# A change to a kernel

A Trainium2 kernel in raw Bass. Each change is traced through the code before it is run; then its result is given, and at the end why.

## The inputs

From the reference program:

~~~python
D_MODEL = 1024
BATCH = 1
SEQ = 256
DEPTH = 2
HEAD_DIM = 64
Q_BLOCK = 128
GLA_HEADS = 4
GLA_DK = 64
GLA_DV = 128
GLA_GATE_RANK = 16
GLA_GATE_TAU = 16.0
GLA_CHUNK = 64
DSA_HEADS = 8
IDX_HEADS = 8
IDX_DIM = 64
DSA_TOPK_MAX = 256
FOX_HEADS = 8
FORGET_BIAS_MEAN = 2.0
DIL_HEADS = 8
DIL_PATTERNS = ((128, 1), (512, 4), (2048, 16))
REL_BUCKETS = 32
REL_MAX_DIST = 2048
REL_HEADS = 8
D_FF = 2816
N_EXPERTS = 8
TOP_K = 2
D_FF_EXPERT = 3584
ALPHA = (2 * DEPTH) ** 0.25
BETA = (8 * DEPTH) ** -0.25
LN_EPS = 1e-5
AB_SPLITS = (GLA_HEADS * GLA_DK, GLA_HEADS * GLA_DK, GLA_HEADS * GLA_DV, GLA_HEADS * GLA_DV, GLA_GATE_RANK,
             DSA_HEADS * HEAD_DIM, DSA_HEADS * HEAD_DIM, DSA_HEADS * HEAD_DIM,
             IDX_HEADS * IDX_DIM, IDX_DIM, IDX_HEADS)
CD_SPLITS = (FOX_HEADS * HEAD_DIM, FOX_HEADS * HEAD_DIM, FOX_HEADS * HEAD_DIM, FOX_HEADS,
             DIL_HEADS * HEAD_DIM, DIL_HEADS * HEAD_DIM, DIL_HEADS * HEAD_DIM)
W_AB = sum(AB_SPLITS)
def setup_inputs(seed=0):
    out = dict(first_inputs(seed))
    for name, value in second_inputs(seed + 1).items():
        if name != "x":
            out[name + "_2"] = value
    return out
def setup_inputs(seed=0):
    import zlib
    import numpy as np
    out = dict(_drawn_inputs(seed))
    spreads = {}
    factors = {'b_gate_a': 4.054,
     'g_norm_a': 8.0,
     'b_forget': 33.664,
     'mix_norm_g_2': 5.167,
     'conv_b_2': 9.813,
     'conv_ln_g_2': 18.81,
     'conv_ln_b_2': 19.562,
     'ffn_norm_g_2': 3.972,
     'final_norm_g_2': 7.738}
    for name, (base, spread) in spreads.items():
        noise = np.random.default_rng([zlib.crc32(name.encode()), seed]).standard_normal(out[name].shape)
        drawn = base * np.exp(spread * noise) if base else spread * noise
        out[name] = jnp.asarray(drawn.astype(out[name].dtype))
    for name, factor in factors.items():
        out[name] = (out[name] * factor).astype(out[name].dtype)
    return out
~~~

## The kernel

This version passes the check below. Parts that the changes do not touch are left out, as marked.

~~~python
import concourse.bass as bass
from concourse import mybir
from contextlib import ExitStack
F32 = mybir.dt.float32
F32R = mybir.dt.float32r
I32 = mybir.dt.int32
U32 = mybir.dt.uint32
ALU = mybir.AluOpType
ACT = mybir.ActivationFunctionType
AX = mybir.AxisListType
P = 128
T = 256
TT = T // P
D = 1024
KT = D // P
H = 8
HD = 64
# ... lines 18 to 27 left out
REL = 384
CONV = 31
# ... lines 30 to 35 left out
NARROW = 168
# ... lines 37 to 45 left out
    return up_unit(c + 1) if c < NCH_M - 1 else L_BODY - 5
SILU_AT = [up_unit(c) + 1 + AHEAD for c in range(NCH_M)]
GATE_AT = [up_unit(c) + 3 + AHEAD for c in range(NCH_M)]
COPY_AT = [turn_unit(c) + AHEAD + (c < NCH_M - 1) for c in range(NCH_M)]
ADDED_AT = [5, 5, 6, 6]
# ... lines 51 to 62 stand in the diff
          mix_norm_g_2, w_in_2, rel_bias_2, conv_w_2, conv_b_2, conv_ln_g_2, conv_ln_b_2, w_out_2,
          ffn_norm_g_2, w_gate_2, w_up_2, w_down_2, final_norm_g_2,
          c_ident, c_cum, c_causal, c_iota, c_onehot, c_rowadd, c_rowsel, out):
    ctx = ExitStack()
    with ctx:
        def sb(name, shape, dt=F32):
            return ctx.enter_context(nc.sbuf_tensor(name, shape, dt))
        def sem(name):
            return ctx.enter_context(nc.semaphore(name))
# ... lines 72 to 76 left out
        xTh = sb("xTh", [P, KT, T], F32R)
        xTl = sb("xTl", [P, KT, T], F32R)
        wnh = sb("wnh", [P, KT * NARROW], F32R)
        wnl = sb("wnl", [P, KT * NARROW], F32R)
        lnw = sb("lnw", [P, 2, D])
        y = sb("y", [P, TT, D])
        ident = sb("ident", [P, P])
        cum = sb("cum", [P, TT, T])
        causal = sb("causal", [P, T])
# ... lines 86 to 88 left out
        bias = sb("bias", [P, H, T])
        bforget = sb("bforget", [8, 1])
        gnorm = sb("gnorm", [P, P])
        cw = sb("cw", [P, 4, 32])
        third_low_at = nc.sbuf_base
        tq = sb("tq", [P, 4, T])
        nr = sb("nr", [P, TT, 512])
        wl3 = nc.alloc_sbuf_tensor_at("wl3", [P, UW], F32R, offset=third_low_at)
        tk = sb("tk", [P, 4, T])
        nv = sb("nv", [P, TT, 512])
        ta = sb("ta", [P, 4, T])
        tb = sb("tb", [P, 4, T])
        nw = sb("nw", [P, TT, 512])
# ... lines 102 to 107 left out
        lg = sb("lg", [P, 2, 512])
        third_at = nc.sbuf_base
        pr = sb("pr", [P, 2, 512])
        pT = sb("pT", [P, 2, 512])
# ... lines 112 to 124 left out
        psum = ctx.enter_context(nc.psum_tensor("psum", [P, 8, 512], F32))
        bank = [psum[:, i, :] for i in range(8)]
        def pair_banks(i, n):
            return psum[:, 2 * (i % 2):2 * (i % 2) + 2, 0:n]
        rel_dram = nc.dram_tensor("rel_scratch", (3, P, H, REL), F32, kind="Internal").ap()
# ... lines 130 to 137 left out
        nvf = nv.rearrange("p t n -> p (t n)")
        gko = nvf[:, 0:768].rearrange("p (c t) -> p c t", c=2)
        wnraw = yf[:, 0:KT * NARROW]
        def early(w):
            return w[:, 0:KT * 152].rearrange("p (k n) -> p k n", k=KT)
# ... lines 143 to 148 stand in the diff
        convg = score.rearrange("p t n -> p (t n)")
        convb = gnat.rearrange("p t n -> p (t n)")
        mixg = lg.rearrange("p a n -> p (a n)")
        hs = tk[:, 0:2, :]
        hn = tk[:, 2:4, :]
        mTh, mTl = (w[:, 0:8 * P].rearrange("p (c f t) -> p c f t", c=2, f=4) for w in (wnh, wnl))
        mh = tk.rearrange("p c t -> p (c t)")[:, 0:FM]
# ... lines 156 to 160 left out
        negmax = small[:, 0:4]
        rsum = small[:, 8:40]
        rinv = small[:, 240:256]
# ... lines 164 to 177 left out
        lf = small[:, 192:208]
# ... lines 179 to 184 left out
        nfT = gnat[0:8, 0, :]
# ... lines 186 to 197 left out
        late_in = sem("late_constants")
        rel_out = sem("rel_rows_out")
        rel_in = [sem(f"rel_bias_in_{i}") for i in range(3)]
# ... lines 201 to 204 left out
        step_done = sem("step_done")
        step_evac = sem("step_copied")
# ... lines 207 to 211 left out
        ls_b = sem("log_sigmoid_ready")
# ... lines 213 to 220 left out
        a_scores = sem("scores_ready")
        a_max = sem("max_ready")
        a_exp = sem("probs_ready")
        a_tr = sem("probs_transposed")
# ... lines 225 to 231 stand in the diff
        x_ready = sem("norm_ready")
        sums_first = sem("sums_first_tile_ready")
        rs_ask = sem("variance_ready")
        rs_got = sem("rstd_ready")
# ... lines 236 to 267 left out
        conv_in = sem("conv_in_ready")
        conv_done = sem("conv_done")
# ... lines 270 to 300 left out
            def at(self, s, n, more=0, rounds=0):
                self.s, self.n, self.more, self.rounds = s, n, more, rounds
        upad = gA[:, :, 0:CONV - 1 + T]
# ... lines 304 to 385 left out
        def _(pe):
            halves = Split()
            steps = [0]
            trs = [0]
            fresh = []
            sums = [0]
            freed = []
            def first_of(ins):
                if freed:
                    ins.then_inc(freed.pop(), 1)
            def split_unit(form):
                u_, loads, i, n = halves.place()
                pe.wait_ge(taken[halves.s][u_], loads)
                w_h, w_l = upper_half[i], lower_half[i]
                if form == "cols":
                    return (w_h.rearrange("p (k n) -> p k n", k=KT), w_l.rearrange("p (k n) -> p k n", k=KT))
                return (w_h.rearrange("p (k n) -> p k n", k=2), w_l.rearrange("p (k n) -> p k n", k=2))
            def split_done():
                freed.append(split_used[halves.s])
            def thirds(o, ws, xs, first, final, turned=False):
                a, b_ = (ws, xs) if not turned else (xs, ws)
                last = pe.matmul(o, a[0], b_[0], start=first, stop=False)
                first_of(last)
                pe.matmul(o, a[0], b_[1], start=False, stop=False)
                return pe.matmul(o, a[1], b_[0], start=False, stop=final)
            def step_bank():
                j = steps[0]
                steps[0] += 1
# ... lines 414 to 423 stand in the diff
                        last = thirds(ps[:, c * T:(c + 1) * T], (h_[:, k, n], l_[:, k, n]), (xTh[:, k, :], xTl[:, k, :]),
# ... lines 425 to 434 stand in the diff
                                      k == 0, k == KT - 1, turned=True)
                last.then_inc(step_done, 1)
                split_done()
            def narrow(part, c0, n):
                ps = step_bank()
                for k in range(KT):
# ... lines 441 to 443 left out
                last.then_inc(step_done, 1)
                pe.wait_ge(step_evac, steps[0])
                ps = step_bank()
                for t in range(TT):
                    last = pe.transpose(ps[:, t * n:(t + 1) * n], nt[0:n, t * P:(t + 1) * P], ident[0:n, 0:n])
                last.then_inc(step_done, 1)
            def transposes(src, n=None, ks=range(KT)):
                for t in range(TT):
                    if n == 0:
                        pe.wait_ge(x_in_sem[t], 16)
                    elif n is not None:
                        pe.wait_ge(x_ready if t else x_half, n)
                    for k in ks:
                        last = pe.transpose(bank[k // 2][:, (k % 2) * T + t * P:(k % 2) * T + (t + 1) * P],
                                            src[:, t, k * P:(k + 1) * P], ident[:, :])
                        first_of(last)
                        if t == 1 and k % 2 == 1:
                            last.then_inc(tr_done, 1)
                fresh.append((trs[0], ks))
                trs[0] += len(ks) // 2
            def need(k):
                if fresh and k % 2 == 0:
                    before, ks = fresh[0]
# ... lines 467 to 469 left out
            def attention(a, q, k, v, between=None, masked=False, forget=False):
                def scores(g):
                    i = g - 8 * a
                    t, hp, n = i // 4, i % 4, P * (i // 4 + 1)
                    if g >= 2:
                        pe.wait_ge(a_max, g - 1)
                    for hh in range(2):
                        rows = slice(HD * hh, HD * hh + HD)
# ... lines 478 to 488 left out
                def turn(g):
                    t = (g - 8 * a) // 4
                    pe.wait_ge(a_exp, g + 1)
                    if g >= 2:
                        pe.wait_ge(a_pT, g - 1)
# ... lines 494 to 499 left out
                    last.then_inc(a_tr, 1)
                def values(g):
                    i = g - 8 * a
                    t, hp = i // 4, i % 4
                    pe.wait_ge(a_pT, g + 1)
                    if hp == 0 and a > 0:
                        pe.wait_ge(a_done, 2 * (a - 1) + t + 1)
# ... lines 507 to 512 left out
                    last.then_inc(a_pv, 1)
                for g in range(8 * a, 8 * a + 10):
                    if g < 8 * a + 8:
                        scores(g)
                    if g == 8 * a + 1 and between is not None:
                        between()
                        pe.wait_ge(step_evac, steps[0])
                    if 8 * a < g <= 8 * a + 8:
# ... lines 521 to 526 stand in the diff
                    h_, l_ = split_unit("rows")
                    for kk, t in ([(kk, t) for kk in range(2) for t in range(TT)] if j < 3 else
                                  [(kk, t) for t in range(TT) for kk in range(2)]):
                        k = 2 * j + kk
                        if t == 0:
                            need(k)
                        m = slice(t * P, (t + 1) * P)
                        for n in range(2):
                            c = slice(n * 512, (n + 1) * 512)
                            last = thirds(bank[4 + 2 * t + n][:, :], (h_[:, kk, c], l_[:, kk, c]),
                                          (xTh[:, k, m], xTl[:, k, m]), k == 0, k == KT - 1, turned=True)
                        if k == KT - 1:
                            last.then_inc(sums_done if t else sums_first, 1)
                    split_done()
                sums[0] += 3 in js
            def up(s, ft, shift=0):
                for w in range(2):
                    h_, l_ = split_unit("cols")
                    for f in range(2):
                        ps = bank[(ft + f) % 4]
# ... lines 547 to 556 left out
            def down(s, c, first, final, shift=0):
                h_, l_ = split_unit("rows")
# ... lines 559 to 612 left out
            for i in range(8):
# ... lines 614 to 618 left out
                for hh in range(2):
                    rows = slice(HD * hh, HD * hh + HD)
# ... lines 621 to 626 left out
            ps = step_bank()
# ... lines 628 to 655 left out
            pe.wait_ge(step_evac, 14)
# ... lines 657 to 664 left out
            def values_projected():
# ... lines 666 to 670 left out
            pe.wait_ge(step_evac, steps[0])
            pe.wait_ge(mask_ready, 1)
            attention(0, tq, tk, nv, values_projected_0, masked=True)
            pe.wait_ge(a_done, 2)
            transposes(u)
            out_projection()
            transposes(x, 1)
# ... lines 678 to 703 stand in the diff
            pe.wait_ge(route_ready, 1)
            ps = step_bank()
            pe.matmul(ps[:, 0:8], cum[:, 0, 0:P], chosen[:, 0:8], start=True, stop=True)
            pe.matmul(ps[:, 8:16], cum[:, 0, P:T], chosen[:, 0:8], start=True, stop=False)
            pe.matmul(ps[:, 8:16], cum[:, 1, P:T], chosen[:, 8:16], start=False, stop=True)
            pe.matmul(ps[0:1, 16:24], ones[:, 0:1], chosen[:, 0:8], start=True, stop=False)
            pe.matmul(ps[0:1, 16:24], ones[:, 0:1], chosen[:, 8:16], start=False, stop=True).then_inc(step_done, 1)
# ... lines 711 to 726 left out
            pe.wait_ge(step_evac, steps[0])
# ... lines 728 to 735 left out
            def expert_up(c, w, j, e):
                if c >= 1 and j == 0:
                    pe.wait_ge(m_gate if w else m_silu, e * NCH_M + c)
                h_, l_ = unit("wide")
# ... lines 740 to 757 left out
            def expert_down(c, e):
                for j in range(2):
                    h_, l_ = unit("rows")
# ... lines 761 to 810 left out
            pe.wait_ge(late_in, 80)
            for i in range(4):
                if i == 0:
                    ps = step_bank()
                last = pe.transpose(ps[:, i * 32:(i + 1) * 32], convw[:, i * P:(i + 1) * P], ident[0:32, 0:32])
            last.then_inc(step_done, 1)
            halves.at(0, LENGTHS[0], trips * L_BODY, trips * (L_BODY // UNITS))
            for _ in range(AHEAD):
                proj_transposed()
            halves.at(1, 0)
            for _ in range(5):
# ... lines 822 to 828 stand in the diff
                    last = pe.transpose(ps[:, c * P:(c + 1) * P], ta[:, c, t * P:(t + 1) * P], ident[:, :])
                last.then_inc(step_done, 1)
            pe.wait_ge(a_done, 8)
            transposes(u, ks=range(4))
            out_projection(range(2))
            pe.wait_ge(conv_out, 2)
            transposes(u, ks=range(4, KT))
# ... lines 836 to 839 left out
        def _(act):
            steps = [0]
            trs = [0]
            chain = [0]
            def link(ins):
                chain[0] += 1
                ins.then_inc(a_chain, 1)
                act.wait_ge(a_chain, chain[0])
            def load(dst, src):
                act.dma_start(dst, src).then_inc(consts_in, 16)
            halves = Split()
            def upper(after=None, count=0):
                u_, loads, i, n = halves.place()
                s_ = halves.s
                act.wait_ge(landed[s_][u_], loads * 16)
                if after is not None:
                    act.wait_ge(after, count)
                elif not isinstance(n, int) or n >= 2:
                    act.wait_ge(split_used[s_], n - 1)
                act.activation(upper_half[i], ring[:, u_, :], ACT.Copy).then_inc(hi_ready[s_], 1)
            def copy_transposed(gs=range(4)):
                for g in gs:
                    trs[0] += 1
                    act.wait_ge(tr_done, trs[0])
                    act.activation(xTh[:, 2 * g:2 * g + 2, :], bank[g].rearrange("p (k t) -> p k t", k=2),
                                   ACT.Copy).then_inc(tr_evac, 1)
# ... lines 866 to 870 left out
            def copy_step(dst, func=ACT.Copy, scale=1.0):
                act.activation(dst, step_out().rearrange("p (k t) -> p k t", k=2), func,
                               scale=scale).then_inc(step_evac, 1)
            def log_sigmoid_parts(ps, z, a):
# ... lines 875 to 878 left out
                act.activation(a, a, ACT.Ln, bias=1.0).then_inc(ls_a, 1)
            def attention(a, between=None):
                def exps(g):
                    t, hp, n = (g - 8 * a) // 4, (g - 8 * a) % 4, P * ((g - 8 * a) // 4 + 1)
                    act.wait_ge(a_max, g + 1)
                    if g >= 2:
                        act.wait_ge(a_tr, g - 1)
                    for hh in range(2):
                        col = (a % 2) * 16 + t * 8 + 2 * hp + hh
                        last = act.activation(pr[:, g % 2, hh * T:hh * T + n], lg[:, g % 2, hh * T:hh * T + n],
                                              ACT.Exp, bias=negmax[:, 2 * (g % 2) + hh:2 * (g % 2) + hh + 1],
                                              accum_out=rsum[:, col:col + 1])
                    last.then_inc(a_exp, 1)
                def copy(g):
                    t = (g - 8 * a) // 4
                    act.wait_ge(a_tr, g + 1)
                    if g >= 2:
                        act.wait_ge(a_pv, g - 1)
                    dst = pT[:, g % 2, :].rearrange("p (h s t) -> p h s t", h=2, s=2)[:, :, 0:t + 1, :]
                    src = bank[6 + g % 2].rearrange("p (h s t) -> p h s t", h=2, s=2)[:, :, 0:t + 1, :]
                    act.activation(dst, src, ACT.Copy).then_inc(a_pT, 1)
                if a >= 2:
                    act.wait_ge(a_done, 2 * (a - 1))
                for g in range(8 * a, 8 * a + 9):
                    if g < 8 * a + 8:
                        exps(g)
                    if g == 8 * a + 1 and between is not None:
# ... lines 906 to 911 stand in the diff
                ft = 2 * c
                for f in range(2):
                    act.wait_ge(up_done[s], ft + f + 1 + shift)
                    if ft + f >= 2:
                        act.wait_ge(gated[s], ft + f - 1 + shift)
                    act.activation(hs[:, f, :], bank[(ft + f) % 4][:, 0:T], ACT.Silu).then_inc(silu_done[s], 1)
                upper()
                for f in range(2):
# ... lines 920 to 922 left out
                    act.activation(hTh[:, c % 2, f, :], hn[:, f, :], ACT.Copy).then_inc(h_high[s], 1)
# ... lines 924 to 980 left out
            for c in range(2):
# ... lines 982 to 984 left out
                for j in range(4):
# ... lines 986 to 989 left out
                    if j > 0:
# ... lines 991 to 993 left out
                        last = act.activation(gko[:, c, o:o + 64 * j], gT[:, c, 0:64 * j], ACT.Exp,
                                              bias=gT[:, c, b_:b_ + 1], scale=-1.0)
# ... lines 996 to 1006 left out
            def copies(*dsts):
                for dst in dsts:
                    copy_step(dst)
                    upper()
# ... lines 1011 to 1013 left out
            upper()
            upper()
            upper()
            upper(sums_done, 1)
            copy_transposed()
            ffn(0)
            copy_transposed()
# ... lines 1021 to 1039 stand in the diff
            copy_transposed()
            act.activation(nt[0:8, :], step_out()[0:8, 0:T], ACT.Copy).then_inc(step_evac, 1)
            act.activation(rl, step_out()[:, 0:16], ACT.Copy).then_inc(step_evac, 1)
            act.wait_ge(gate_ask, 1)
            act.activation(e2[:, 2:4], e2[:, 0:2], ACT.Exp).then_inc(gate_got, 1)
            ps = step_out()
            link(act.activation(slot, ps[:, 0:16], ACT.Copy))
            act.activation(counts[0:1, :], ps[0:1, 16:24], ACT.Copy).then_inc(step_evac, 1)
            def gathered(n):
                for i in range(2):
                    act.wait_ge(xe_done, n * 2 + (i - 1))
                    act.activation(xTh[:, 4 * i:4 * i + 4, 0:P], bank[6 + i].rearrange("p (k t) -> p k t", k=4),
                                   ACT.Copy).then_inc(xe_ready, 1)
            def turned(n):
                act.wait_ge(pt_done, n)
                act.activation(dispT[:, :], bank[6][:, 0:T], ACT.Copy)
                act.activation(slotg[:, :], bank[7][:, 0:1], ACT.Copy).then_inc(pt_ready, 1)
# ... lines 1057 to 1130 left out
        def _(dve):
            chain = [0]
            norms = [0]
            def link(ins):
                chain[0] += 1
                ins.then_inc(v_chain, 1)
                dve.wait_ge(v_chain, chain[0])
# ... lines 1138 to 1145 left out
            def lower():
                u_, _, i, n = halves.place()
                s_ = halves.s
                dve.wait_ge(hi_ready[s_], n + 1)
                dve.tensor_tensor(lower_half[i], ring[:, u_, :], upper_half[i].bitcast(F32), ALU.subtract)\
                   .then_inc(taken[s_][u_], 1)
            trs = [0]
            def lower_transposed(gs=range(4)):
                for g in gs:
                    trs[0] += 1
                    dve.wait_ge(tr_evac, trs[0])
                    k = slice(2 * g, 2 * g + 2)
                    dve.tensor_tensor(xTl[:, k, :], bank[g].rearrange("p (k t) -> p k t", k=2),
                                      xTh[:, k, :].bitcast(F32), ALU.subtract).then_inc(tr_low, 1)
# ... lines 1160 to 1206 left out
            def rms_norm(dst, n_sq, signals, *sums):
# ... lines 1208 to 1219 left out
                for t in range(TT):
                    dve.wait_ge(rs_got, asked[t])
                    dve.scalar_tensor_tensor(dst[:, t, :], x[:, t, :], rstd[:, t:t + 1], w,
                                             ALU.mult, ALU.mult).then_inc(signals[t], 1)
            def pairs(ap, n):
                return ap.rearrange("p (h s) -> p h s", h=2)[:, :, 0:n]
            def attention(a, add, v_off, between=None, taps=0):
                for g in range(8 * a, 8 * a + 8):
                    if g == 8 * a + 2 and between is not None:
                        between()
                    t, hp, n = (g - 8 * a) // 4, (g - 8 * a) % 4, P * ((g - 8 * a) // 4 + 1)
                    dve.wait_ge(a_scores, g + 1)
                    if g >= 2:
                        dve.wait_ge(a_exp, g - 1)
                    link(dve.tensor_tensor(pairs(lg[:, g % 2, :], n), pair_banks(g, n),
                                           add(hp, T - n), ALU.add))
                    dve.tensor_reduce(negmax[:, 2 * (g % 2):2 * (g % 2) + 2], pairs(lg[:, g % 2, :], n),
                                      AX.X, ALU.max, negate=True).then_inc(a_max, 1)
                    for _ in range(taps):
                        next_tap()
                for t in range(TT):
                    dve.wait_ge(a_pv, 8 * a + 4 * (t + 1))
                    r0 = (a % 2) * 16 + t * 8
                    link(dve.reciprocal(rinv[:, t * 8:t * 8 + 8], rsum[:, r0:r0 + 8]))
                    dve.tensor_tensor(u[:, t, v_off:v_off + 512].rearrange("p (h d) -> p h d", h=8),
# ... lines 1245 to 1250 stand in the diff
                for _ in range(before):
                    lower()
                ft = 2 * c
                for f in range(2):
# ... lines 1255 to 1288 left out
            for i in range(8):
                t, hp, n = i // 4, i % 4, P * (i // 4 + 1)
# ... lines 1291 to 1354 left out
            def two_units():
                lower()
                lower()
            two_units()
            dve.wait_ge(rel_in[0], 16)
# ... lines 1360 to 1363 left out
            layer_norm(y, sums_done, 1)
            lower_transposed()
            lower()
            ffn(0)
            layer_norm(y, down_done[0], NCH_D)
            lower_transposed()
# ... lines 1370 to 1382 stand in the diff
            lower()
            dve.wait_ge(step_evac, STEPS_ROUTER)
            tiles = [slice(8 * t, 8 * t + 8) for t in range(TT)]
            def both(step):
                for t, s8 in enumerate(tiles):
# ... lines 1388 to 1391 left out
            dve.tensor_tensor(e2[:, 0:2], best[:, 1:16:8], best[:, 0:16:8], ALU.subtract).then_inc(gate_ask, 1)
# ... lines 1393 to 1395 left out
            dve.tensor_tensor(chosen, oh1, oh2, ALU.add).then_inc(route_ready, 1)
# ... lines 1397 to 1407 left out
            dve.wait_ge(step_evac, STEPS_ROUTER + 1)
# ... lines 1409 to 1451 left out
            def expert_out(n):
                dve.tensor_scalar(y[:, 0, 512:1024], bank[5][:, :], slotg[:, 0:1], None, ALU.mult).then_inc(ye_ready, 1)
            assert halves.n == LENGTHS[0] + AHEAD
            with dve.Fori(0, trips) as e:
# ... lines 1456 to 1458 left out
                for p in range(AHEAD, L_BODY + AHEAD):
# ... lines 1460 to 1472 left out
                    lower()
            dve.wait_ge(unit_used, trips * L_BODY + 1)
            expert_out(trips)
            for i in range(4):
                scatter_add(trips, i)
            halves.at(1, 0)
# ... lines 1479 to 1495 stand in the diff
                        last = dve.scalar_tensor_tensor(ta[:, c, :], upad[:, c, j:j + T], cw[:, c, j:j + 1], ta[:, c, :],
                                                        ALU.mult, ALU.add)
                link(last)
            while taps[0] < CONV - 16:
# ... lines 1500 to 1502 left out
            dve.wait_ge(rel_in[2], 16)
            attention(3, relative(), 0, two_units, taps=2)
            assert taps[0] == CONV
            dve.nop().then_inc(conv_done, 1)
            lower_transposed(range(2))
            dve.wait_ge(step_evac, STEPS_CONV)
            dve.wait_ge(late_in, 80)
            moments(lambda t: nr[:, t, :], range(TT), 512)
            for t in range(TT):
                link(dve.scalar_tensor_tensor(nr[:, t, :], nr[:, t, :], mv[:, 2 * t:2 * t + 1], convg,
                                              ALU.subtract, ALU.mult))
                dve.scalar_tensor_tensor(nr[:, t, :], nr[:, t, :], rstd[:, t:t + 1], convb,
                                         ALU.mult, ALU.add).then_inc(conv_n, 1)
# ... lines 1516 to 1525 left out
        def _(pool):
# ... lines 1527 to 1531 left out
            def bias_table(i):
                src = bass.AP(rel_dram.tensor, i * P * H * REL + P - 1, [[H * REL - 1, P], [REL, H], [1, T]])
# ... lines 1534 to 1544 left out
            def lower(s_, n):
                halves.at(s_, n)
                u_, _, i, n = halves.place()
                pool.wait_ge(hi_ready[s_], n + 1)
                pool.tensor_tensor(lower_half[i], ring[:, u_, :], upper_half[i].bitcast(F32), ALU.subtract)\
                    .then_inc(taken[s_][u_], 1)
            def link(ins):
                chain[0] += 1
                ins.then_inc(g_chain, 1)
                pool.wait_ge(g_chain, chain[0])
# ... lines 1555 to 1557 left out
            for i in range(3):
                pool.wait_ge(step_evac, 7 + i)
                pool.dma_start(rel_dram[i].rearrange("t h j -> h t j"),
                               relrow[:, i, :].unsqueeze(1).broadcast_to([H, P, REL])).then_inc(rel_out, 16)
# ... lines 1562 to 1565 left out
            pool.wait_ge(a_done, 2)
# ... lines 1567 to 1570 left out
            pool.dma_start(rowsel[:, :, :], c_rowsel).then_inc(late_in, 16)
# ... lines 1572 to 1574 left out
            pool.wait_ge(a_done, 6)
            bias_table(2)
            pool.wait_ge(late_in, 16)
            pool.dma_start(convw[0:31, :], conv_w_2[0]).then_inc(late_in, 16)
            pool.dma_start(convw[31:32, :], conv_b_2).then_inc(late_in, 16)
            pool.dma_start(convg[:, :], conv_ln_g_2.broadcast_to([P, 512])).then_inc(late_in, 16)
            pool.dma_start(convb[:, :], conv_ln_b_2.broadcast_to([P, 512])).then_inc(late_in, 16)
            lower(0, LENGTHS[0])
            rstd_tiles()
            weights(3, (ln_g[1, 1:2, :], ln_b[1, 1:2, :]))
            pool.dma_start(mixg, mix_norm_g_2.broadcast_to([P, D])).then_inc(ln_in, 16)
# ... lines 1586 to 1604 stand in the diff
            weights(6, (final_norm_g_2.rearrange("(a d) -> a d", a=1),))
            rstd_tiles()
def constants():
    import numpy as np
    t = np.arange(T)
    cum = (t[:, None] <= t[None, :]).astype(np.float32).reshape(TT, P, T).transpose(1, 0, 2)
# ... lines 1611 to 1621 left out
    rowsel = np.zeros((8, 8, P), np.float32)
    for h in range(8):
        rowsel[h, h] = 1
# ... lines 1625 to 1651 left out
~~~

## The check

Each version is built for the chip and then run in the instruction-level simulator with its race detector on. The run must end, and the outputs must be finite and agree with the reference within bounds. A version can fail by a data race, a semaphore race, a deadlock, NaN or inf, wrong values, a read of memory that it has not written, or a refusal by the build. The simulator fills memory that was never written with NaN and refuses most reads of bytes that still belong to an earlier tile.

## Change 1, to the kernel above

~~~diff
--- before.py
+++ after.py
@@ -51,12 +51,22 @@
 TURNED_AT = 9
 DISPATCH_AT = 16
 GATHERED_AT = up_unit(NCH_M - 1) + 4 + AHEAD
+CD_SCORES = [0, 1, 2, 3, 4, 5, 6, 7, 10, 11, 12, 13, 16, 16, 17, 18]
+CD_TURNED = [2, 3, 4, 5, 6, 7, 8, 9, 12, 13, 14, 15, 17, 18, 19, 20]
+CD_VALUES = [3, 4, 5, 6, 7, 8, 9, 10, 13, 14, 15, 16, 18, 19, 20, 21]
+CD_OUT_TURNED = [9, 15, 20, 22]
+CD_FIRST = 8
+def at(places, gap):
+    return [s for s, p in enumerate(places) if p == gap]
+def step_of(g):
+    t = g // 2 % 2
+    return g // 4, t, 2 * (g // 4 % 2) + g % 2, P * (t + 1)
 AB = dict(qa=0, ka=256, va=512, ra=1024, ga=1536, qb=1552, kb=2064, vb=2576, qi=3088, ki=3600, wi=3664)
 CD = dict(qc=0, kc=512, vc=1024, fc=1536, qd=1544, kd=2056, vd=2568)
 B2 = dict(q=0, k=512, v=1024, a=1536, g=2048)
 AB_ORDER = [AB["qi"], AB["qi"] + 256, AB["qa"], AB["ka"], AB["va"], AB["va"] + 256, AB["ra"], AB["ra"] + 256,
             AB["qb"], AB["qb"] + 256, AB["kb"], AB["kb"] + 256, AB["vb"], AB["vb"] + 256]
-CD_ORDER = [CD[n] + 256 * i for n in ("qc", "kc", "vc", "qd", "kd", "vd") for i in range(2)]
+CD_ORDER = [CD[n + h] + 256 * i for h in "cd" for i in range(2) for n in "qkv"]
 B2_ORDER = [B2[n] + 256 * i for n in ("a", "g", "q", "k", "v") for i in range(2)]
 def build(nc, x_in, ln_g, ln_b, rel_table, w_in_ab, w_gate_a, b_gate_a, g_norm_a, w_out_ab, w_in_cd,
           b_forget, w_out_cd, w1_dense, w3_dense, w2_dense, w_router, w1_moe, w3_moe, w2_moe,
@@ -143,6 +153,7 @@
         def later(w):
             return w[:, KT * 152:KT * NARROW].rearrange("p (k n) -> p k n", k=KT)
         hTh, hTl = (w[:, 0:4 * T].rearrange("p (c f t) -> p c f t", c=2, f=2) for w in (wnh, wnl))
+        uTh, uTl = (w[:, 0:4 * T].rearrange("p (k t) -> p k t", k=4) for w in (wnh, wnl))
         gaf = gA.rearrange("p h n -> p (h n)")
         rowsel = gaf[0:8, 0:8 * P].rearrange("p (h t) -> p h t", h=8)
         convw = gT.rearrange("p c t -> p (c t)")[0:32, :]
@@ -225,7 +236,9 @@
         a_pT = sem("probs_copied")
         a_pv = sem("probs_used")
         a_done = sem("heads_normed")
-        mix_done = sem("mixer_out_ready")
+        o_turned = sem("mixer_out_transposed")
+        o_high = sem("mixer_out_upper")
+        o_low = sem("mixer_out_lower")
         sums_done = sem("sums_ready")
         sums_evac = sem("sums_copied")
         x_half = sem("norm_first_tile_ready")
@@ -414,10 +427,12 @@
                 if j >= 2:
                     pe.wait_ge(step_evac, j - 1)
                 return bank[6 + j % 2]
-            def proj_transposed():
+            def proj_transposed(middle=None):
                 ps = step_bank()
                 h_, l_ = split_unit("cols")
                 for c in range(2):
+                    if c == 1 and middle is not None:
+                        middle()
                     n = slice(c * P, (c + 1) * P)
                     for k in range(KT):
                         need(k)
@@ -425,10 +440,12 @@
                                       k == 0, k == KT - 1)
                 last.then_inc(step_done, 1)
                 split_done()
-            def proj_natural():
+            def proj_natural(middle=None):
                 ps = step_bank()
                 h_, l_ = split_unit("cols")
                 for t in range(TT):
+                    if t == 1 and middle is not None:
+                        middle()
                     m = slice(t * P, (t + 1) * P)
                     for k in range(KT):
                         last = thirds(ps[:, t * 256:(t + 1) * 256], (h_[:, k, :], l_[:, k, :]), (xTh[:, k, m], xTl[:, k, m]),
@@ -521,6 +538,72 @@
                         turn(g - 1)
                     if g >= 8 * a + 2:
                         values(g - 2)
+            projected = {}
+            def group_scores(g, q, k, forget=False):
+                G, t, hp, n = step_of(g)
+                if g % 4 == 0:
+                    pe.wait_ge(step_evac, projected["k", G])
+                if g >= 2:
+                    pe.wait_ge(a_max, g - 1)
+                for hh in range(2):
+                    rows = slice(HD * hh, HD * hh + HD)
+                    o = bank[g % 2][:, hh * T:hh * T + n]
+                    last = pe.matmul(o, q[rows, hp, t * P:(t + 1) * P], k[rows, hp, 0:n], start=True, stop=not forget)
+                    first_of(last)
+                    if forget:
+                        last = pe.matmul(o, rowsel[:, 2 * hp + hh, :], nfT[:, 0:n], start=False, stop=True)
+                last.then_inc(a_scores, 1)
+            def group_turn(g, to, before):
+                G, t, hp, n = step_of(g)
+                pe.wait_ge(a_exp, g + 1)
+                pe.wait_ge(a_pT, before)
+                for hh in range(2):
+                    for s in range(t + 1):
+                        last = pe.transpose(to[:, (2 * hh + s) * P:(2 * hh + s + 1) * P],
+                                            pr[:, g % 2, hh * T + s * P:hh * T + (s + 1) * P], ident[:, :])
+                        first_of(last)
+                last.then_inc(a_tr, 1)
+            def group_values(g, v, to):
+                G, t, hp, n = step_of(g)
+                pe.wait_ge(a_pT, g + 1)
+                if g % 4 == 0:
+                    pe.wait_ge(step_evac, projected["v", G])
+                    pe.wait_ge(a_done, G - 1)
+                for hh in range(2):
+                    h = 2 * hp + hh
+                    o = t * 256 + (2 * (g % 2) + hh) * HD
+                    for s in range(t + 1):
+                        last = pe.matmul(to[:, o:o + HD], pT[:, g % 2, (2 * hh + s) * P:(2 * hh + s + 1) * P],
+                                         v[:, s, h * HD:(h + 1) * HD], start=(s == 0), stop=(s == t))
+                        first_of(last)
+                last.then_inc(a_pv, 1)
+            def turn_out(j, to, groups, scored):
+                pe.wait_ge(a_done, groups)
+                pe.wait_ge(a_max, scored)
+                for kk in range(2):
+                    for t in range(TT):
+                        last = pe.transpose(to[:, kk * T + t * P:kk * T + (t + 1) * P],
+                                            u[:, t, (2 * j + kk) * P:(2 * j + kk + 1) * P], ident[:, :])
+                        first_of(last)
+                last.then_inc(o_turned, 1)
+            def out_unit(j, turned, middle=None):
+                h_, l_ = split_unit("rows")
+                pe.wait_ge(o_low, turned)
+                for i, (kk, t) in enumerate([(kk, t) for kk in range(2) for t in range(TT)] if j < 3 else
+                                            [(kk, t) for t in range(TT) for kk in range(2)]):
+                    if i == 2 and middle is not None:
+                        middle()
+                    k = 2 * j + kk
+                    m = slice(t * P, (t + 1) * P)
+                    xs = (uTh[:, k, m], uTl[:, k, m]) if k < 4 else (xTh[:, k, m], xTl[:, k, m])
+                    for n in range(2):
+                        c = slice(n * 512, (n + 1) * 512)
+                        last = thirds(bank[4 + 2 * t + n][:, :], (h_[:, kk, c], l_[:, kk, c]), xs,
+                                      k == 0, k == KT - 1, turned=True)
+                    if k == KT - 1:
+                        last.then_inc(sums_done if t else sums_first, 1)
+                split_done()
+                sums[0] += j == 3
             def out_projection(js=range(4)):
                 pe.wait_ge(step_evac, steps[0])
                 for j in js:
@@ -678,26 +761,49 @@
             ffn(0)
             transposes(x, 2)
             narrow(later, 0, 8)
-            for _ in range(4):
-                proj_transposed()
-            for _ in range(2):
-                proj_natural()
-            pe.wait_ge(ls_b, 2)
-            ps = step_bank()
-            for t in range(TT):
-                last = pe.matmul(ps[0:8, 0:T], lf[:, t * 8:(t + 1) * 8], cum[:, t, :], start=(t == 0), stop=(t == 1))
-                if t == 0:
-                    first_of(last)
-            last.then_inc(step_done, 1)
-            for _ in range(4):
-                proj_transposed()
+            def cd_gap(i):
+                for s in at(CD_SCORES, i):
+                    if s == 9:
+                        pe.wait_ge(o_low, 1)
+                    if s == 12:
+                        pe.wait_ge(o_low, 2)
+                    if s < 8:
+                        group_scores(CD_FIRST + s, tq, tk, forget=True)
+                    else:
+                        group_scores(CD_FIRST + s, ta, tb)
+                for s in at(CD_TURNED, i):
+                    g = CD_FIRST + s
+                    group_turn(g, bank[2] if s >= 12 else bank[2 + s % 2], g if s >= 13 else g - 1)
+                for s in at(CD_VALUES, i):
+                    group_values(CD_FIRST + s, nv if s < 8 else nw, bank[(4, 5, 4, 3)[s // 4]])
+                for j in at(CD_OUT_TURNED, i):
+                    turn_out(j, bank[(1, 0, 0, 1)[j]], 2 + j + 1, CD_FIRST + (8, 11, 15, 16)[j])
+            for w in range(12):
+                middle = (lambda: cd_gap(2 * w - 6)) if w >= 3 else None
+                if w % 3 < 2:
+                    proj_transposed(middle)
+                else:
+                    proj_natural(middle)
+                if w % 3 > 0:
+                    projected["kv"[w % 3 - 1], CD_FIRST // 4 + w // 3] = steps[0]
+                if w >= 3:
+                    cd_gap(2 * w - 5)
+                if w == 2:
+                    pe.wait_ge(ls_b, 2)
+                    ps = step_bank()
+                    for t in range(TT):
+                        last = pe.matmul(ps[0:8, 0:T], lf[:, t * 8:(t + 1) * 8], cum[:, t, :], start=(t == 0), stop=(t == 1))
+                        if t == 0:
+                            first_of(last)
+                    last.then_inc(step_done, 1)
+                    pe.wait_ge(step_evac, steps[0])
+                    pe.wait_ge(late_in, 16)
             pe.wait_ge(step_evac, steps[0])
-            pe.wait_ge(late_in, 16)
-            attention(1, tq, tk, nv, values_projected, forget=True)
-            attention(2, ta, tb, nw)
-            pe.wait_ge(a_done, 6)
-            transposes(u)
-            out_projection()
+            pe.wait_ge(a_done, 5)
+            for j in range(4):
+                out_unit(j, j + 1, (lambda: cd_gap(18 + 2 * j)) if j < 3 else None)
+                if j < 3:
+                    cd_gap(19 + 2 * j)
             transposes(x, 3)
             pe.wait_ge(sums_evac, sums[0])
             narrow(later, 8, 8)
@@ -822,7 +928,7 @@
                 proj_transposed()
             pe.wait_ge(step_evac, steps[0])
             attention(3, tq, tk, nv, values_projected)
-            pe.wait_ge(conv_done, 2)
+            pe.wait_ge(conv_done, 1)
             for t in range(TT):
                 ps = step_bank()
                 for c in range(4):
@@ -906,6 +1012,27 @@
                         between()
                     if g > 8 * a:
                         copy(g - 1)
+            def group_exps(g):
+                G, t, hp, n = step_of(g)
+                act.wait_ge(a_max, g + 1)
+                act.wait_ge(a_tr, g - 1)
+                for hh in range(2):
+                    col = G % 4 * 8 + t * 4 + 2 * (g % 2) + hh
+                    last = act.activation(pr[:, g % 2, hh * T:hh * T + n], lg[:, g % 2, hh * T:hh * T + n],
+                                          ACT.Exp, bias=negmax[:, 2 * (g % 2) + hh:2 * (g % 2) + hh + 1],
+                                          accum_out=rsum[:, col:col + 1])
+                last.then_inc(a_exp, 1)
+            def group_copy(g, of):
+                t = step_of(g)[1]
+                act.wait_ge(a_tr, g + 1)
+                act.wait_ge(a_pv, g - 1)
+                dst = pT[:, g % 2, :].rearrange("p (h s t) -> p h s t", h=2, s=2)[:, :, 0:t + 1, :]
+                src = of.rearrange("p (h s t) -> p h s t", h=2, s=2)[:, :, 0:t + 1, :]
+                act.activation(dst, src, ACT.Copy).then_inc(a_pT, 1)
+            def out_upper(j, of, turned):
+                act.wait_ge(o_turned, turned)
+                dst = uTh[:, 2 * j:2 * j + 2, :] if j < 2 else xTh[:, 2 * j:2 * j + 2, :]
+                act.activation(dst, of.rearrange("p (k t) -> p k t", k=2), ACT.Copy).then_inc(o_high, 1)
             def silus(s, c, before, shift=0):
                 for _ in range(before):
                     upper()
@@ -1021,19 +1148,34 @@
             act.wait_ge(consts_in, CONSTS)
             act.activation(nt[0:8, :], step_out()[0:8, 0:T], ACT.Identity, bias=bforget[:, 0:1]).then_inc(step_evac, 1)
             log_sigmoid_parts(step_out()[:, 0:16], flz, fla)
-            for q, k, v in ((tq, tk, nv), (ta, tb, nw)):
-                for i in range(2):
+            def cd_gap(i):
+                for s in at(CD_TURNED, i):
+                    group_copy(CD_FIRST + s, bank[2] if s >= 12 else bank[2 + s % 2])
+                for s in at(CD_SCORES, i):
+                    group_exps(CD_FIRST + s)
+                for j in at(CD_OUT_TURNED, i):
+                    out_upper(j, bank[(1, 0, 0, 1)[j]], j + 1)
+            for w in range(12):
+                q, k, v = ((tq, tk, nv), (ta, tb, nw))[w // 6]
+                i = w // 3 % 2
+                if w >= 3:
+                    cd_gap(2 * w - 6)
+                if w % 3 == 0:
                     copy_step(q[:, 2 * i:2 * i + 2, :], scale=HD ** -0.5)
-                    upper()
-                copies(k[:, 0:2, :], k[:, 2:4, :])
-                if q is tq:
-                    copies(v[:, :, 0:256], v[:, :, 256:512])
+                elif w % 3 == 1:
+                    copy_step(k[:, 2 * i:2 * i + 2, :])
+                else:
+                    copy_step(v[:, :, 256 * i:256 * i + 256])
+                upper()
+                if w == 2:
                     act.activation(nfT, step_out()[0:8, 0:T], ACT.Copy, scale=-1.0).then_inc(step_evac, 1)
-            attention(1, lambda: copies(nw[:, :, 0:256], nw[:, :, 256:512]))
-            attention(2)
-            copy_transposed()
-            upper()
-            upper()
+                if w >= 3:
+                    cd_gap(2 * w - 5)
+            for j in range(2):
+                cd_gap(18 + 2 * j)
+                upper()
+                cd_gap(19 + 2 * j)
+            cd_gap(22)
             upper()
             upper(a_done, 6)
             upper(sums_done, 2)
@@ -1245,6 +1387,27 @@
                                       bank[4 + t].rearrange("p (h d) -> p h d", h=8),
                                       rinv[:, t * 8:t * 8 + 8].unsqueeze(2).broadcast_to([P, 8, HD]),
                                       ALU.mult).then_inc(a_done, 1)
+            def group_add(g, add):
+                G, t, hp, n = step_of(g)
+                dve.wait_ge(a_scores, g + 1)
+                dve.wait_ge(a_exp, g - 1)
+                link(dve.tensor_tensor(pairs(lg[:, g % 2, :], n), pairs(bank[g % 2], n), add(hp, T - n), ALU.add))
+                dve.tensor_reduce(negmax[:, 2 * (g % 2):2 * (g % 2) + 2], pairs(lg[:, g % 2, :], n),
+                                  AX.X, ALU.max, negate=True).then_inc(a_max, 1)
+            def group_normed(G, c0, of):
+                dve.wait_ge(a_pv, 4 * G + 4)
+                r = rinv[:, G % 2 * 8:G % 2 * 8 + 8]
+                link(dve.reciprocal(r, rsum[:, G % 4 * 8:G % 4 * 8 + 8]))
+                dve.tensor_tensor(u[:, :, c0:c0 + 256].rearrange("p t (h d) -> p t h d", h=4),
+                                  of.rearrange("p (t h d) -> p t h d", t=2, h=4),
+                                  r.rearrange("p (t h) -> p t h", t=2).unsqueeze(3).broadcast_to([P, TT, 4, HD]),
+                                  ALU.mult).then_inc(a_done, 1)
+            def out_lower(j, of, turned):
+                dve.wait_ge(o_high, turned)
+                k = slice(2 * j, 2 * j + 2)
+                high, low = (uTh, uTl) if j < 2 else (xTh, xTl)
+                dve.tensor_tensor(low[:, k, :], of.rearrange("p (k t) -> p k t", k=2),
+                                  high[:, k, :].bitcast(F32), ALU.subtract).then_inc(o_low, 1)
             def relative():
                 return lambda hp, lo: bias[:, 2 * hp:2 * hp + 2, lo:T]
             def gates(s, c, before, shift=0):
@@ -1370,13 +1533,28 @@
             for _ in range(3):
                 lower()
             log_sigmoid(flz, fla, lf, 2)
-            for _ in range(8):
+            def causally(hp, lo):
+                return causal[:, lo:T].unsqueeze(1).broadcast_to([P, 2, T - lo])
+            def cd_gap(i):
+                for s in at(CD_SCORES, i):
+                    if s == 8:
+                        dve.wait_ge(rel_in[1], 16)
+                    group_add(CD_FIRST + s, causally if s < 8 else relative())
+                for s in at(CD_VALUES, i):
+                    if s % 4 == 3:
+                        group_normed(CD_FIRST // 4 + s // 4, 256 * (s // 4), bank[(4, 5, 4, 3)[s // 4]])
+                for j in at(CD_OUT_TURNED, i):
+                    out_lower(j, bank[(1, 0, 0, 1)[j]], j + 1)
+            lower()
+            for w in range(3, 12):
+                cd_gap(2 * w - 6)
+                cd_gap(2 * w - 5)
                 lower()
-            attention(1, lambda hp, lo: causal[:, lo:T].unsqueeze(1).broadcast_to([P, 2, T - lo]), 0, two_units)
-            dve.wait_ge(rel_in[1], 16)
-            attention(2, relative(), 512)
-            lower_transposed()
-            two_units()
+            for j in range(2):
+                cd_gap(18 + 2 * j)
+                cd_gap(19 + 2 * j)
+                lower()
+            cd_gap(22)
             halves.skip()
             layer_norm(y, sums_done, 2)
             lower_transposed()
@@ -1479,17 +1657,17 @@
             dve.wait_ge(sc_added, trips * 4 + 4)
             layer_norm(u)
             rms_norm(u, 0, (x_half, x_ready))
-            dve.memset(upad[:, 0:3, 0:CONV - 1], 0.0)
+            dve.memset(upad[:, 0:4, 0:CONV - 1], 0.0)
             lower_transposed()
             for _ in range(2):
                 lower()
             dve.wait_ge(conv_in, 1)
-            link(dve.tensor_tensor(upad[:, 0:3, CONV - 1:], ta[:, 0:3, :], tb[:, 0:3, :], ALU.mult))
+            link(dve.tensor_tensor(upad[:, 0:4, CONV - 1:], ta[:, 0:4, :], tb[:, 0:4, :], ALU.mult))
             taps = [0]
             def next_tap():
                 j = taps[0]
                 taps[0] += 1
-                for c in range(3):
+                for c in range(4):
                     if j == 0:
                         last = dve.tensor_scalar(ta[:, c, :], upad[:, c, 0:T], cw[:, c, 0:1], cw[:, c, 31:32], ALU.mult, ALU.add)
                     else:
@@ -1586,19 +1764,6 @@
             rstd_tiles()
             rstd_tiles()
             weights(5, (ffn_norm_g_2,))
-            product = nw[:, 0, 0:T]
-            pool.memset(upad[:, 3, 0:CONV - 1], 0.0)
-            pool.wait_ge(conv_in, 1)
-            link(pool.tensor_tensor(upad[:, 3, CONV - 1:], ta[:, 3, :], tb[:, 3, :], ALU.mult))
-            for j in range(CONV):
-                factor = cw[:, 3, j:j + 1].broadcast_to([P, T])
-                if j == 0:
-                    link(pool.tensor_tensor(ta[:, 3, :], upad[:, 3, 0:T], factor, ALU.mult))
-                    link(pool.tensor_tensor(ta[:, 3, :], ta[:, 3, :], cw[:, 3, 31:32].broadcast_to([P, T]), ALU.add))
-                else:
-                    link(pool.tensor_tensor(product, upad[:, 3, j:j + T], factor, ALU.mult))
-                    link(pool.tensor_tensor(ta[:, 3, :], ta[:, 3, :], product, ALU.add))
-            pool.nop().then_inc(conv_done, 1)
             rstd_of(2)
             lower(1, 11)
             rstd_tiles()
~~~

### Trace

1. The diff, hunk by hunk.
- Schedule lists CD_SCORES, CD_TURNED, CD_VALUES, CD_OUT_TURNED; `step_of`; CD_ORDER becomes q, k, v per half.
- `uTh`, `uTl` are views of wnh, wnl columns 0:1024.
- `mix_done` goes; `o_turned`, `o_high`, `o_low` come.
- Both projections gain `middle`.
- PE gains group_scores (banks 0, 1), group_turn (2, 3), group_values (4, 5, 4, 3), turn_out (1, 0, 0, 1) and out_unit (banks 4 to 7).
- PE CD phase is rewritten; `conv_done` target goes from 2 to 1.
- ACT gains group_exps, group_copy, out_upper; its CD phase is rewritten.
- DVE gains group_add, group_normed, out_lower; its CD phase is rewritten.
- DVE conv covers four channels; Pool's channel 3 is removed.

2. Indices. g = 8+s. g=8: G=2, t=0, hp=0; g=14: G=3, t=1, hp=2; g=23: G=5, t=1, hp=3. Even G uses hp 0 and 1, the first 256 columns of q, k and v; odd G uses the second. CD_ORDER delivers qc, kc, vc half 0 at w=0..2, half 1 at w=3..5, then d. Scores s=0, 4, 8, 12 stand at gaps 0, 4, 10, 16, in w=3, 5, 8, 11. `projected["k", G]` was set at w=1, 4, 7, 10. Values s=0, 4, 8, 12 stand at gaps 3, 7, 13, 18, after w=2, 5, 8, 11 set the v key. Each key exists and each source is evacuated before its read.

3. Score banks 0 and 1. `pe.wait_ge(a_max, g - 1)` makes the DVE read of g-2 complete. O0 uses bank 1 and waits a_max 16, so all of s<8 has been read. S9 reuses bank 1 after `pe.wait_ge(o_low, 1)`. O1 uses bank 0 and waits a_max 19, which covers g=18, the last even one. S12 waits o_low 2. O2 in bank 0 waits 23 (g=22); O3 in bank 1 waits 24. Each overwrite is covered.

4. Turn banks. Up to s=12 the wait is a_pT >= g-1, so the copy of g-2 in the same bank is done; s=12 waits 19, which covers g=18 in bank 2. From s=13 every turn uses bank 2 and waits a_pT >= g, the immediately preceding copy. Bank 3 last held s=11; V12 waits a_pT 21, so it is free.

5. Value banks. G=4 reuses bank 4 after `a_done >= 3`, when G=2 has been normalised. G=5 takes bank 3. Out sums open banks 4 to 7 only after `step_evac, steps[0]` and `a_done, 5`. Is an open accumulation disturbed by a middle gap? Gaps 18 to 22 write banks 0, 1, 2 and 3 only, so no start flag clears bits in banks 4 to 7. Within a value bank each 64-column group closes before the next begins.

6. Do two row tiles meet in one score bank? The old reader used `pair_banks(g, n)`, one bank per hh. The new line is `o = bank[g % 2][:, hh * T:hh * T + n]`, with operand rows 0:64 and then 64:128. The Trainium skill, on PSUM, says writes from different row tiles of one tiling mode at the same time may collide; on TensorE it says matmuls start and complete in program order, which does not by itself exclude overlap. For s>=8 nothing stands between the two halves. This is a hazard on the chip. The columns are disjoint (0:n and 256:256+n), and both writes come from one in-order queue, so values and address ordering are right. Whether the simulator models row-tile overlap is not shown. This stays open.

7. Counts. a_done is 2 after attention 0, then one for each of G=2..5, giving 6. That matches `upper(a_done, 6)`, Pool's wait of 6 and the final 8. a_pv for G is 4G+4: 12, 16, 20, 24. rsum columns G%4*8 are 16, 24, 0, 8, and attention 3 returns to 16 after a_done 4. Step count is unchanged: twelve projections plus the forget sum. The removed transposes(u), copy_transposed and lower_transposed each take four groups out of their own count.

8. Unit counts. ACT had 12+5 uppers and now has 12+2+3. DVE had 8+2+2 lowers after the first three and now has 1+9+2. The places before these loops are left out, but the totals agree.

9. Deadlock, first trips. DVE add s=0 needs a_scores 9. ACT E0 needs a_max 9. PE T0 at gap 2 needs a_exp 9, given by E0 at gap 0. C0 at gap 2 needs a_tr 9, and E2 needs a_tr 9. V0 at gap 3 needs a_pT 9. Everything needed is earlier on the other queues. At w=3 the ACT upper may wait for a PE half to be released; S1's first matmul releases it through `first_of`, needing only a_max 8.

10. Middle. Gap 9: T7 needs a_exp 16 (gap 7) and a_pT 14 (C5, gap 7). O0 needs a_done 3; V3 stands at gap 6. S9 at gap 11 needs o_low 1, from U0 and L0 at gap 9. V7 at gap 10 gives a_done 4 before O1 at gap 15.

11. Last. Gap 16: E13 needs a_tr 20, T11 at gap 15. V11 needs a_pT 20, C11 at gap 15, so a_done 5 comes. Gap 18: S15 needs a_max 22; T13 needs a_pT 21 (C12); C13 needs a_tr 22. Gap 19: T14 needs a_exp 23 and a_pT 22, and its first transpose releases the previous half. Gap 20: T15 needs a_pT 23 (C14). Gap 21: V15 needs a_pT 24 (C15, gap 20). Gap 22: O3 needs a_done 6, then U3, L3, and out_unit(3) gets o_low 4. No cycle appears. Unit 15's lower is not the skipped one.

12. uTh and xTh. uTh takes columns 0:1024; `later` starts at 1216, so the router weights survive. hTh there was read by ffn(0) matmuls, before O0 on PE. xTh blocks 4 to 7 are overwritten only after O2, O3, which PE issues after every projection; o_turned therefore follows their completion. out_unit reads after o_low 1..4.

13. Other shared buffers. pr, lg and negmax reuse waits a_tr >= g-1 and a_exp >= g-1. pT waits a_pv >= g-1. nfT and rowsel are read after step_evac and late_in 16; convb lands on gnat only after a_done 6. `dve.wait_ge(rel_in[1], 16)` precedes s=8. ls_b comes from DVE before its fourth lower, so PE's earlier wait is met. Aliases of u are in left-out lines.

14. Operands. group_normed has three free dimensions (t, h, d), one PSUM input and fp32 output to SBUF, with the reciprocal linked. This suits the three 3-D patterns of tensor_tensor.

15. Conv. DVE now clears and fills upad channel 3, and cw channel 3 is already loaded. `ta[:, c, :]` runs over four channels, each round ended by `link(last)`. conv_done receives one increment, matching `pe.wait_ge(conv_done, 1)`. `product` in nw has no remaining user. No printed line uses mix_done.

16. Weighing. Banks, counts and queue order close. The riskiest new access is the two-head score write into `bank[g % 2]`; its later reuse is closed by `pe.wait_ge(a_max, g - 1)`, but the row-tile overlap of step 6 is not closed and would surface as a bank conflict if modelled. Since both writes are same-queue and disjoint, the forecast leans to a pass, with that as the main risk.

Verdict before the run: it passes the check (chance of passing: 66 in 100).

### Result

The version failed with a data race.

~~~text
PsumBankConflict: PSUM bank conflict (core 0): PE WRITE(psum) and the earlier PE WRITE(psum) both use PSUM bank 0, partitions 0-31, and nothing orders them: the earlier instruction is PE instruction #2553 and engine PE is only synchronized with PE instructions through #2528. PSUM collision: two Tensor Engine matmuls from different row tiles (stationary operands at SBUF partitions 0 and 64, tiling mode 64x128) write the same PSUM bank quadrant (partitions 0-127 and 0-127) without ordering. The PE array runs different row tiles of one tiling mode concurrently; on trn2 this is NRT error 1004 (PSUM_COLLISION) at 4 or more fp32 columns per matmul and silently wrong sums at 1-2 columns.
Prior Instruction I-2756 :  PE Matmult wait:S[max_ready]>=7 out=[dt.float32@psum_set:[[4096, 128], [1, 128]]] in=[dt.float32@tk_set:[[1024, 64], [1, 128]], dt.float32@tq_set:[[1024, 64], [1, 128]]] start_tensor_calc=True stop_tensor_calc=False tile_size=(64, 128) tile_position=(0, 0) 
Current Instruction I-2758 :  PE Matmult out=[dt.float32@psum_set+256:[[4096, 128], [1, 128]]] in=[dt.float32@tk_set+65536:[[1024, 64], [1, 128]], dt.float32@tq_set+65536:[[1024, 64], [1, 128]]] start_tensor_calc=True stop_tensor_calc=False tile_size=(64, 128) tile_position=(64, 0) 
~~~

## Trying a fix

Step 6 found this fault and left it open: `group_scores` puts both heads into `bank[g % 2]`, I-2756 from row tile (0, 0) and I-2758 from (64, 0), with PE synchronized only through #2528. This repair orders head 1 after head 0 completes; all eight banks are occupied. A separate matmul carries that signal, apart from `first_of`.

~~~diff
--- before.py
+++ after.py
@@ -240,4 +240,5 @@
         o_high = sem("mixer_out_upper")
         o_low = sem("mixer_out_lower")
+        head_scored = sem("first_head_scored")
         sums_done = sem("sums_ready")
         sums_evac = sem("sums_copied")
@@ -549,8 +550,14 @@
                     rows = slice(HD * hh, HD * hh + HD)
                     o = bank[g % 2][:, hh * T:hh * T + n]
-                    last = pe.matmul(o, q[rows, hp, t * P:(t + 1) * P], k[rows, hp, 0:n], start=True, stop=not forget)
+                    m = n if forget else n // 2
+                    last = pe.matmul(o[:, 0:m], q[rows, hp, t * P:(t + 1) * P], k[rows, hp, 0:m], start=True, stop=not forget)
                     first_of(last)
                     if forget:
                         last = pe.matmul(o, rowsel[:, 2 * hp + hh, :], nfT[:, 0:n], start=False, stop=True)
+                    else:
+                        last = pe.matmul(o[:, m:n], q[rows, hp, t * P:(t + 1) * P], k[rows, hp, m:n], start=True, stop=True)
+                    if hh == 0:
+                        last.then_inc(head_scored, 1)
+                        pe.wait_ge(head_scored, g - CD_FIRST + 1)
                 last.then_inc(a_scores, 1)
             def group_turn(g, to, before):
~~~

Each step's first head signals `head_scored` on its last matmul, and PE waits for that count, 1 to 16, before the second row tile writes. The split of the unmasked scores leaves `first_of` its own instruction, so none carries two increments. Both pieces are whole sums over disjoint columns, so a start flag harms nothing. The new wait needs only an earlier PE matmul and adds no cycle. The main risk is a later fault hidden by this early stop, or one more semaphore than fits. Chance of passing: 72 in 100.

The patched version passed the check.

The pass confirms that the `head_scored` wait orders the two heads and that the split sums agree; the patched version was not run on a chip. It cures the fault and gives up the overlap of the two heads inside a step. Only head 0 can need the split for `first_of`; head 1's is spare. "All eight banks are occupied" is too strong: `group_values` first writes bank 5 at gap 7.

## Why change 1 failed

The deciding rule is on the Trainium skill's PSUM page: different row tiles of one tiling mode may not write one bank × quadrant at once, and software must order them. Disjoint columns do not help. Before the change, the two banks read through `pair_banks` gave each head its own. A chip would be harmed too: such writes raise error 1004 at four or more fp32 columns, and these are at least 128 wide.

The trace in hindsight. Step 6 named the exact pair and then left it open: "Whether the simulator models row-tile overlap is not shown." Step 16 turned that into a leaning to a pass because "both writes are same-queue and disjoint". Neither protects. Matmuls of different row tiles run concurrently, and completion in program order does not keep their writes apart. Step 6's "so values and address ordering are right" therefore did not follow.

Step 6's "For s>=8 nothing stands between the two halves" is true, but it does not clear s<8. The reported conflict is at s=0, where the `rowsel` matmul is issued between them; the race detector took no ordering from it.

Step 3's "Each overwrite is covered" holds for reuse between steps but did not look inside a step. The patched version keeps the banks and gaps of steps 3, 4 and 5 and passes. The counts in steps 4, 7, 8 and 11 hold.

To carry over. When a change lets matmuls from different row tiles of one tiling mode, such as K=64 operands at partitions 0 and 64, write the same PSUM bank and quadrant, treat it as a collision unless a wait or an explicit drain orders them; disjoint columns and a shared PE queue do not.
